# A change to a kernel

A Trainium2 kernel in raw Bass. Each change is traced through the code before it is run; then its result is given, and at the end why.

## The inputs

From the reference program:

~~~python
D_MODEL = 1024
BATCH = 1
SEQ = 512
DEPTH = 2
DEC_BATCH = 8
DEC_SEQ = 8
PAST_LEN = 1024
PAGE_SIZE = 128
D_A = D_MODEL // 2
CONV_W = 3
HD_B = 64
D_B = D_MODEL // 2
H_B = D_B // HD_B
R_W = 64
R_A = 64
R_G = 128
N_SHIFT = 3 * D_B + R_W + R_A + R_G
LNX_EPS = 64e-5
H_C = 4
DH_C = 64
Q_W = 2 * H_C * DH_C
K_W = 2 * H_C * DH_C
D_C = H_C * 2 * DH_C
SUBLN_EPS = 1e-5
Q_BLOCK = 128
N_IN = 3 * D_A + N_SHIFT + Q_W + K_W + D_C + 3 * D_MODEL
D_FF = 2816
NORM_EPS = 1e-6
kernel_name = 'hybrid_conv_rwkv7_diffattn_decoder_step'
~~~

The reference program's inputs, by name, type and shape:

~~~text
x_prompt: float32 [1, 512, 1024]
x_sample: float32 [8, 8, 1024]
cache_k: float32 [2, 80, 128, 8, 64]
cache_v: float32 [2, 80, 128, 4, 128]
state_wkv: float32 [2, 8, 8, 64, 64]
state_shift: float32 [2, 8, 1792]
state_conv: float32 [2, 8, 2, 512]
page_table: int32 [8, 8]
ffn1_norm: float32 [2, 1024]
ffn1_w_gate: float32 [2, 1024, 2816]
ffn1_w_up: float32 [2, 1024, 2816]
ffn1_w_down: float32 [2, 2816, 1024]
mix_norm: float32 [2, 1024]
w_in: float32 [2, 1024, 7936]
conv_w: float32 [2, 3, 512]
tm_mu: float32 [2, 1792]
w_up_w: float32 [2, 64, 512]
w0: float32 [2, 512]
a_up_w: float32 [2, 64, 512]
a0: float32 [2, 512]
g_up_w: float32 [2, 128, 512]
k_k: float32 [2, 512]
k_a: float32 [2, 512]
r_k: float32 [2, 8, 64]
lnx_w: float32 [2, 512]
lnx_b: float32 [2, 512]
lam_q1: float32 [2, 64]
lam_k1: float32 [2, 64]
lam_q2: float32 [2, 64]
lam_k2: float32 [2, 64]
subln_w: float32 [2, 128]
w_branch_a: float32 [2, 512, 1024]
w_branch_b: float32 [2, 512, 1024]
w_branch_c: float32 [2, 512, 1024]
w_out: float32 [2, 1024, 1024]
ffn2_norm: float32 [2, 1024]
ffn2_w_gate: float32 [2, 1024, 2816]
ffn2_w_up: float32 [2, 1024, 2816]
ffn2_w_down: float32 [2, 2816, 1024]
final_norm: float32 [1024]
~~~

## The kernel

This version passes the check below. Parts that the changes do not touch are left out, as marked.

~~~python
import math
from contextlib import ExitStack
import numpy as np
import concourse.bass as bass
from concourse import mybir
F32 = mybir.dt.float32
F32R = mybir.dt.float32r
I32 = mybir.dt.int32
ALU = mybir.AluOpType
ACT = mybir.ActivationFunctionType
AX = mybir.AxisListType
ds = bass.ds
# ... lines 13 to 17 left out
KF = FF // P
HF = KF // 2
# ... lines 20 to 27 left out
CZ = NSHIFT // P
# ... lines 29 to 40 left out
VEC = {}
# ... lines 42 to 81 left out
    first = np.where(tt < TP, tt % W == 0, tt % TS == 0)
# ... lines 83 to 86 left out
        e[r, m[r] % 2, (m[r] // 2) * TS + q[r]] = 1.0
    c["combine"] = e.reshape(P, -1)
    li = np.array([0.8 - 0.6 * math.exp(-0.3 * l) for l in range(L)])
    c["lam_init"] = np.broadcast_to(np.concatenate([li, 1.0 - li])[None, :], (P, 2 * L))
    return {k: np.ascontiguousarray(v, dtype=np.float32) for k, v in c.items()}
class Steps:
    def __init__(self, sem, stage, book, new):
        self.sem, self.stage, self.book, self.new = sem, stage, book, new
        self.n, self.per, self.it, self.start = 0, 0, None, 0
        self.credit = book.get((stage, "per"), 0)
    def loop(self, it):
        if self.it is None:
            self.start = self.n
        self.it, self.n = it, self.start
        self.per = self.book.get((self.stage, "per"), 0)
    def end(self, turns):
        per = self.n - self.start
        self.new[(self.stage, "per")] = per
        self.it, self.n = None, self.start + turns * per
    def did(self, ins, name=None):
        ins.then_inc(self.sem, 1)
        self.n += 1
        if name is not None:
            assert self.new.get((self.stage, name), self.n) == self.n, (self.stage, name)
            self.new[(self.stage, name)] = self.n
    def own(self, eng):
        v = self.credit + self.n
        if self.it is not None:
            v = self.it * self.per + v
        elif v == 0:
            return
        eng.wait_ge(self.sem, v)
    def at(self, name):
        return self.credit + self.book.get((self.stage, name), 1)
    def wait(self, eng, name, it=0):
        v = self.credit + self.book.get((self.stage, name), 1)
        per = self.book.get((self.stage, "per"), 0)
        if not isinstance(it, int) or it:
            v = it * per + v
        eng.wait_ge(self.sem, v)
class Weights:
    def __init__(self, core, steps, given):
        self.core = core
        self.A, self.V, self.Q = steps
        self.given = given
        self.order, self.place_of = [], {}
        self.loads = []
        self.landed = [0] * 5
        self.freed = [None] * 5
        self.sent = 0
        self.turn = 0
        self.next = {}
    def load(self, j, src):
        self.landed[j] += 1
        self.loads.append((j, src, self.freed[j]))
        return 16 * self.landed[j]
    def block(self, key, tile, j=None, count=0, made=None):
        self.place_of[key] = len(self.order)
        self.order.append((key, tile, j, count, made))
    def plain(self, key, src):
        j = self.turn % 4
        self.turn += 1
        count = self.load(j, src)
        self.freed[j] = f"lo{key}"
        self.block(key, self.core.raw_block[j][:, 0:src.shape[1], :], j, count)
    def send(self, sp, upto):
        core = self.core
        for n in range(self.sent, upto):
            j, src, free = self.loads[n]
            if n >= self.given:
                if free is not None:
                    sp.wait_ge(self.V.sem, self.V.at(free))
                sp.dma_start(core.raw_block[j][:, 0:src.shape[1], :], src).then_inc(core.block_in[j], 16)
        self.sent = upto
    def high(self, act):
        n = self.next.get("high", 0)
        if n == len(self.order):
            return
        self.next["high"] = n + 1
        key, tile, j, count, made = self.order[n]
# ... lines 167 to 173 stand in the diff
        self.A.did(act.activation(out, tile, ACT.Copy), f"hi{key}")
    def low(self, dve):
        n = self.next.get("low", 0)
        if n == len(self.order):
            return
        self.next["low"] = n + 1
        key, tile, j, count, made = self.order[n]
        hi, lo = (t[n % 3][:, 0:tile.shape[1], :] for t in (self.core.slot_hi, self.core.slot_lo))
        dve.wait_ge(self.A.sem, self.A.at(f"hi{key}"))
        self.V.did(dve.tensor_tensor(lo, tile, hi.bitcast(F32), ALU.subtract), f"lo{key}")
    def pieces(self, key):
        n = self.place_of[key]
        return self.core.slot_hi[n % 3], self.core.slot_lo[n % 3]
class Sevens:
    def __init__(self, core, weights, steps, tag, before):
        self.core, self.weights, self.tag, self.before = core, weights, tag, before
        self.A, self.V, self.Q, self.G = steps
        self.at = {}
    def pair(self, p, parity, left, right, plain=False):
        w, raw = self.weights, self.core.raw_block
        j22 = 3 + parity
        n11 = w.load(0, left[:, 0:4, :])
        n22 = w.load(j22, right[:, 4:8, :])
        n12 = w.load(1, right[:, 0:4, :])
        n21 = w.load(2, left[:, 4:8, :])
        if plain:
            w.freed[0], w.freed[1], w.freed[2], w.freed[j22] = (f"lo{n}_{p}" for n in ("B11", "B12", "B21", "B22"))
        else:
            w.freed[0], w.freed[1], w.freed[2], w.freed[j22] = f"t1_{p}", f"loT1_{p}", f"t4_{p}", f"loB22_{p}"
        self.at[p] = (n11, n12, n21, n22, j22)
    def block(self, p, name):
        w, core = self.weights, self.core
        n11, n12, n21, n22, j22 = self.at[p]
        key = f"{name}_{p}"
        if name == "B11":
            w.block(key, core.raw_block[0][:], 0, n11)
        elif name == "B12":
            w.block(key, core.raw_block[1][:], 1, n12)
        elif name == "B21":
            w.block(key, core.raw_block[2][:], 2, n21)
# ... lines 214 to 226 stand in the diff
            if p > first:
                self.block(p - 1, "T4")
                self.block(p - 1, "B22")
            for name in ("B21", "T2", "T1", "T3"):
                self.block(p, name)
    def plain_blocks(self, p):
        for name in ("B11", "B12", "B21", "B22"):
            self.block(p, name)
    def before_it(self, p):
        last = p - 2 if p == self.first + 1 else p - 1
        return last if last >= 0 else None
    def sums_t31(self, dve, p):
# ... lines 239 to 251 stand in the diff
        if self.before_it(p) is not None:
            dve.wait_ge(V.sem, V.at(f"loT4_{self.before_it(p)}"))
        dve.wait_ge(V.sem, V.at(f"t1_{p}"))
        V.did(dve.tensor_tensor(core.t2[:], core.raw_block[1][:], core.raw_block[j22][:], ALU.subtract), f"t2_{p}")
    def open_pair(self, dve, p):
        self.sums_t31(dve, p)
        self.sum_t2(dve, p)
    def scalar_first(self, act):
        for _ in range(2):
            self.weights.high(act)
    def vector_first(self, dve):
        for _ in range(2):
            self.weights.low(dve)
    def sum_t4(self, dve, p):
        core, V = self.core, self.V
        dve.wait_ge(core.block_in[2], self.at[p][2])
        dve.wait_ge(V.sem, V.at(f"loT2_{p}"))
        V.did(dve.tensor_tensor(core.t2[:], core.t2[:], core.raw_block[2][:], ALU.add), f"t4_{p}")
    def left(self, name):
        core = self.core
        if name[0] == "A":
            c0, t = 4 * (name[2] == "2"), slice(NH * (name[1] == "2"), NH * (name[1] == "2") + NH)
            return lambda c: (core.h_hi[:, c0 + c, t], core.h_lo[:, c0 + c, t])
        s = ("S2", "S4", "S3", "S1").index(name)
        return lambda c: (core.s_hi[:, s, c, :], core.s_lo[:, s, c, :])
    def product(self, pe, p, name, left, out, start, ready=None):
        core = self.core
        pe.wait_ge(self.V.sem, self.V.at(f"lo{name}_{p}"))
        w_hi, w_lo = self.weights.pieces(f"{name}_{p}")
        operand = self.left(left)
        for c in range(4):
            if ready is not None:
                ready(c)
            hi, lo = operand(c)
            pe.matmul(out, w_hi[:, c, :], hi, start=(start and c == 0), stop=False, skip_group_check=not start)
            pe.matmul(out, w_hi[:, c, :], lo, start=False, stop=False, skip_group_check=not start)
            mm = pe.matmul(out, w_lo[:, c, :], hi, start=False, stop=(c == 3), skip_group_check=not start)
        self.Q.did(mm, f"used{name}_{p}")
    def y(self, p):
        return self.core.E[1][:, p % 2, 0:NH]
    def x(self):
        return self.core.D[0][:, 0, 0:NH]
    def z(self):
        return self.core.D[0][:, 1, 0:NH]
    def p4(self, pe, p):
        pe.wait_ge(self.A.sem, self.A.at(f"u3_{p}"))
        self.product(pe, p, "T4", "A22", self.y(p), False)
    def p3(self, pe, p):
        pe.wait_ge(self.V.sem, self.V.at(f"c22_{p}"))
        self.product(pe, p, "B22", "S4", self.z(), False)
    def plain_pair(self, pe, p, given):
        core, V, tag = self.core, self.V, self.tag
        E, D = core.E[1], core.D[0]
        banks = ((E, "B11", 0), (D, "B12", 0), (E, "B21", 4), (D, "B22", 4))
        for n, (out, name, c0) in enumerate(banks):
            if name == "B12" and self.before is not None:
                pe.wait_ge(V.sem, V.at(self.before))
            if name == "B21":
                core.stat_pe(pe, tag, V, self.Q)
            pe.wait_ge(V.sem, V.at(f"lo{name}_{p}"))
            w_hi, w_lo = self.weights.pieces(f"{name}_{p}")
            for c in range(4):
                if not given:
                    pe.wait_ge(V.sem, V.at(f"{tag}lo{c0 + c}"))
                for half in range(2):
                    t, o = slice(half * NH, half * NH + NH), out[:, half, 0:NH]
                    pe.matmul(o, w_hi[:, c, :], core.h_hi[:, c0 + c, t], start=(c0 + c == 0), stop=False)
                    pe.matmul(o, w_hi[:, c, :], core.h_lo[:, c0 + c, t], start=False, stop=False)
                    mm = pe.matmul(o, w_lo[:, c, :], core.h_hi[:, c0 + c, t], start=False, stop=(c0 + c == KD - 1))
            self.Q.did(mm, f"used{name}_{p}")
    def turn(self, pe, p, before):
        V, tag = self.V, self.tag
        second = p == self.first + 1
        pe.wait_ge(V.sem, V.at(f"g2_{p - 1 if second else p - 2}"))
        self.product(pe, p, "B11", "A11", self.y(p), True)
        first = before != "pair"
        if not first:
            self.p4(pe, p - 1)
            self.p3(pe, p - 1)
            pe.wait_ge(V.sem, V.at(f"g1_{p - 1}"))
# ... lines 332 to 343 left out
        core, tag, ahead = self.core, self.tag, lambda: self.weights.high(act)
# ... lines 345 to 362 left out
        core, V, tag, p = self.core, self.V, self.tag, self.first
# ... lines 364 to 415 left out
class FeedForward(Sevens):
    def __init__(self, core, l, which, weights, steps, first, tag, next_tag, before, next_vec, last=False, own_vec=None):
        super().__init__(core, weights, steps, tag, before)
        self.l, self.first, self.next_tag, self.next_vec, self.last = l, first, next_tag, next_vec, last
        self.own_vec = own_vec
        tile = core.region(f"{which}{l}", core.r0)
        self.a_hi, self.a_lo = tile("a_hi", [P, HF, NT], F32R), tile("a_lo", [P, HF, NT], F32R)
# ... lines 423 to 430 left out
        self.parts = ((0, 4), (4, 8), (8, HF))
        cols = lambda f: slice(f * P, (f + 1) * P)
        for h in range(2):
            p0 = first + h * HF
            for q in range(HF):
                f = h * HF + q
# ... lines 437 to 439 left out
            self.blocks(p0 + (h == 0), HF - (h == 0))
            for j, c in enumerate(ORDER):
                for b, (lo, hi) in enumerate(self.parts):
                    weights.plain(self.down(h, j, b), wd[:, h * HF + lo:h * HF + hi, cols(c)])
                    if j == b == 0:
                        self.block(p0 + HF - 1, "T4")
                        self.block(p0 + HF - 1, "B22")
        self.sends = len(weights.loads)
        self.after = f"ev{tag}1_{KD - 1}"
# ... lines 449 to 452 left out
    def down_block(self, pe, h, j, b):
        out = self.core.D[1 - j % 2]
        lo, hi = self.parts[b]
        key = self.down(h, j, b)
        V = self.V
        if b == 0:
            if j >= 2:
                pe.wait_ge(V.sem, V.at(f"ev{self.tag}{h}_{j - 2}"))
            elif j == 1:
                pe.wait_ge(V.sem, V.at(f"c12_{self.first + h * HF + HF - 1}"))
            elif h == 1:
                pe.wait_ge(V.sem, V.at(f"ev{self.tag}0_{KD - 2}"))
        pe.wait_ge(V.sem, V.at(f"lo{key}"))
        w_hi, w_lo = self.weights.pieces(key)
        for c in range(lo, hi):
            if j == 0:
                pe.wait_ge(V.sem, V.at(f"{self.tag}a{h}_{c}"))
            for half in range(2):
# ... lines 471 to 473 left out
                mm = pe.matmul(o, w_lo[:, c - lo, :], self.a_hi[:, c, t], start=False, stop=(c == HF - 1))
        self.Q.did(mm, f"used{key}")
    def tensor(self, pe):
        core = self.core
        for h in range(2):
            p0 = self.first + h * HF
            for q in range(HF):
# ... lines 481 to 484 left out
            for j in range(KD):
                for b in range(3):
                    self.down_block(pe, h, j, b)
                    if j == b == 0:
                        self.p4(pe, p0 + HF - 1)
                        self.p3(pe, p0 + HF - 1)
# ... lines 491 to 495 left out
    def high(self, act, h, q):
        p = self.first + h * HF + q
        act.wait_ge(self.V.sem, self.V.at(f"prod_{p}"))
        self.A.did(act.activation(self.a_hi[:, q, :], self.prod[:], ACT.Copy), f"ah_{p}")
    def scalar(self, act, carried):
        core, ahead = self.core, lambda: self.weights.high(act)
        for h in range(2):
            p0 = self.first + h * HF
            for q in range(HF):
# ... lines 505 to 530 left out
            for j in range(KD):
                for b in range(3):
# ... lines 533 to 535 left out
                    if j == 0 and b == 1:
                        self.high(act, h, HF - 1)
# ... lines 538 to 544 left out
        core, c = self.core, ORDER[j]
# ... lines 546 to 549 left out
    def times_up(self, dve, h, q):
        p = self.first + h * HF + q
# ... lines 552 to 555 left out
        self.V.did(dve.tensor_tensor(self.prod[:], self.up[:], self.sil[:], ALU.mult), f"prod_{p}")
    def low(self, dve, h, q):
        p = self.first + h * HF + q
        dve.wait_ge(self.A.sem, self.A.at(f"ah_{p}"))
        self.V.did(dve.tensor_tensor(self.a_lo[:, q, :], self.prod[:], self.a_hi[:, q, :].bitcast(F32), ALU.subtract),
                   f"{self.tag}a{h}_{q}")
    def add_down(self, dve, h, j):
        core = self.core
        dve.wait_ge(self.Q.sem, self.Q.at(f"used{self.down(h, j, 2)}"))
        xs = core.x[:, ORDER[j], :].rearrange("p (b t) -> p b t", b=2)
        self.V.did(dve.scalar_tensor_tensor(xs, core.D[1 - j % 2][:, :, 0:NH], 0.5, xs, ALU.mult, ALU.add),
                   f"ev{self.tag}{h}_{j}")
    def vector(self, dve, carried, follow):
        core, V, ahead = self.core, self.V, lambda: self.weights.low(dve)
        r = core.rstd
        one, two = (slice(0, NH), slice(NH, NT))
        for h in range(2):
            p0 = self.first + h * HF
            for q in range(HF):
                p = p0 + q
                gate, last_gate = self.gate[p % 2], self.gate[1 - p % 2]
                if h == q == 0:
                    self.plain_dve(dve, carried, gate[:], self.up[:], False)
                    continue
                if q and p > self.first + 1:
                    self.sums_t31(dve, p)
                    ahead()
                    self.c22(dve, p - 1, self.up[:, two])
                    self.sum_t2(dve, p)
                    ahead()
                    self.g2(dve, p - 1, last_gate[:, two])
                    ahead()
                    self.c12(dve, p - 1, self.up[:, one])
                else:
                    ahead()
                self.sum_t4(dve, p)
                ahead()
                self.g1(dve, p, gate[:, one])
                ahead()
                dve.wait_ge(V.sem, V.at(f"g1_{p}"))
                V.did(dve.tensor_tensor(gate[:, one], gate[:, one], r[:, one], ALU.mult), f"g1r_{p}")
                ahead()
                if q:
                    self.times_up(dve, h, q - 1)
                ahead()
                if q:
                    self.low(dve, h, q - 1)
            ahead()
            self.c22(dve, p, self.up[:, two])
            ahead()
            self.g2(dve, p, self.gate[p % 2][:, two])
            ahead()
            self.c12(dve, p, self.up[:, one])
            for j in range(KD):
                for b in range(3):
                    if j == b == 0:
                        continue
                    if b == 0:
                        self.add_down(dve, h, j - 1)
                    if (j, b) == (KD - 1, 2) and h == 0:
                        self.open_pair(dve, p + 1)
                    ahead()
                    if j == 0 and b == 1:
                        self.times_up(dve, h, HF - 1)
                        self.low(dve, h, HF - 1)
                    if h == 1 and j and b == 1 and not self.last:
                        core.tail_low(dve, ORDER[j - 1], self.A, V, self.next_tag, self.next_vec)
                    if h == 1 and j and b == 2:
                        core.tail_acc(dve, j - 1, self.A, V, self.next_tag)
                        if j >= 3 and j % 2 and not self.last:
                            core.sums_lo(dve, j // 2 - 1, self.A, V, self.next_tag)
            if h == 0:
                self.add_down(dve, h, KD - 1)
        self.add_down(dve, 1, KD - 1)
        if not self.last:
            core.tail_low(dve, ORDER[KD - 1], self.A, V, self.next_tag, self.next_vec)
        ahead()
        core.tail_acc(dve, KD - 1, self.A, V, self.next_tag)
    def pool(self, pool, carried):
        core = self.core
# ... lines 636 to 644 stand in the diff
            for q in range(4):
                core.sums(pool, q, self.A, self.G, self.next_tag)
class Project(Sevens):
    def __init__(self, core, l, runs, dest, weights, steps, first, tag, before, spills):
        super().__init__(core, weights, steps, tag, before)
        self.l, self.first, self.dest, self.spills, self.next_tag = l, first, dest, spills, None
        tile = core.region(f"project{l}", core.r0)
        self.s1, self.u2, self.u3 = (tile(n, [P, NH]) for n in ("s1", "u2", "u3"))
        win = core.io["w_in"].rearrange("l (c p) n -> p (l c) n", p=P)[:, l * KD:(l + 1) * KD, :]
        tiles = [f + i for f, n in runs for i in range(n)]
        self.pairs = len(tiles) // 2
        for q in range(self.pairs):
            left, right = (win[:, :, c * P:(c + 1) * P] for c in tiles[2 * q:2 * q + 2])
            self.pair(first + q, q % 2, left, right, q == 0)
        self.plain_blocks(first)
        self.blocks(first + 1, self.pairs - 1)
        self.block(first + self.pairs - 1, "T4")
        self.block(first + self.pairs - 1, "B22")
        self.sends = len(weights.loads)
    def sync(self, sp):
        core, V = self.core, self.V
        self.weights.send(sp, self.weights.sent + 8)
        sp.wait_ge(V.sem, V.at(f"{self.tag}acc{KD - 1}"))
        sp.dma_start(core.x_d, core.x[:]).then_inc(core.spilled, 16)
        self.weights.send(sp, self.sends)
        last = self.first + self.pairs - 1
        sp.wait_ge(V.sem, V.at(f"loB22_{last}"))
        sp.wait_ge(V.sem, V.at(f"loT1_{last}"))
        for s in range(2):
            sp.dma_start(core.raw[s][:], core.gate_tile(self.l, s)).then_inc(core.w_loaded[s], 16)
        for s in range(2):
            sp.wait_ge(core.w_loaded[s], 16)
        sp.wait_ge(core.spilled, 16 * self.spills)
    def tensor(self, pe):
        self.plain_pair(pe, self.first, False)
        for p in range(self.first + 1, self.first + self.pairs):
            self.turn(pe, p, f"c12_{self.first}" if p == self.first + 1 else "pair")
        self.p4(pe, self.first + self.pairs - 1)
        self.p3(pe, self.first + self.pairs - 1)
    def scalar(self, act, carried):
        ahead = lambda: self.weights.high(act)
        self.plain_act(act, carried, None)
        for p in range(self.first + 1, self.first + self.pairs):
            later = p > self.first + 1
            ahead()
            if later:
                self.copy_u3(act, p - 1)
            ahead()
            self.copy_s1(act, p)
            ahead()
            if later:
                ahead()
            ahead()
            self.copy_u2(act, p)
            ahead()
            if later:
                ahead()
        self.copy_u3(act, p)
    def tile(self, p, s):
        return self.dest[:, 2 * (p - self.first) + s, :]
    def vector(self, dve, carried, follow):
        V, ahead = self.V, lambda: self.weights.low(dve)
        r = self.core.rstd
        one, two = (slice(0, NH), slice(NH, NT))
        def scale(p, s, t):
            out = self.tile(p, s)[:, t]
            V.did(dve.tensor_tensor(out, out, r[:, t], ALU.mult))
        self.plain_dve(dve, carried, self.tile(self.first, 0), self.tile(self.first, 1), True)
        for p in range(self.first + 1, self.first + self.pairs):
            later = p > self.first + 1
            if later:
                self.sums_t31(dve, p)
                ahead()
                self.c22(dve, p - 1, self.tile(p - 1, 1)[:, two])
                self.sum_t2(dve, p)
                ahead()
                self.g2(dve, p - 1, self.tile(p - 1, 0)[:, two])
                ahead()
                self.c12(dve, p - 1, self.tile(p - 1, 1)[:, one])
            else:
                ahead()
            self.sum_t4(dve, p)
            ahead()
            self.g1(dve, p, self.tile(p, 0)[:, one])
            ahead()
            dve.wait_ge(V.sem, V.at(f"g1_{p}"))
            scale(p, 0, one)
            ahead()
            if later:
                dve.wait_ge(V.sem, V.at(f"c12_{p - 1}"))
                scale(p - 1, 1, slice(0, NT))
            ahead()
        self.c22(dve, p, self.tile(p, 1)[:, two])
        self.g2(dve, p, self.tile(p, 0)[:, two])
        self.c12(dve, p, self.tile(p, 1)[:, one])
# ... lines 740 to 746 stand in the diff
        self.y, self.y_hi, self.y_lo, self.m_hi, self.m_lo = y, y_hi, y_lo, m_hi, m_lo
        self.A, self.V, self.Q, self.G = steps
        self.gates = [tile(f"gate{i}", [P, 3, NT]) for i in range(3)]
        self.part, self.acc = tile("part", [P, NT]), tile("acc", [P, NT])
        self.next_tag, self.next_vec = next_tag, next_vec
        self.branches = 3 * KD
        wb = [core.io[f"w_branch_{b}"].rearrange("l (c p) n -> p (l c) n", p=P)[:, l * CB:(l + 1) * CB, :] for b in "abc"]
        wo = core.io["w_out"].rearrange("l (c p) n -> p (l c) n", p=P)[:, l * KD:(l + 1) * KD, :]
        self.sends = []
        for n in range(self.branches):
            weights.plain(f"br{n}", wb[n % 3][:, :, n // 3 * P:(n // 3 + 1) * P])
            self.sends.append(len(weights.loads))
        for j, c in enumerate(ORDER):
            for b in range(2):
                weights.plain(f"out{j}_{b}", wo[:, 4 * b:4 * b + 4, c * P:(c + 1) * P])
        self.sends.append(len(weights.loads))
        self.after = f"evm{KD - 2}"
        self.tag = "merge"
    def sync(self, sp):
        core, V = self.core, self.V
        for n in range(self.branches):
            self.weights.send(sp, self.sends[n])
            if n == 6:
                sp.dma_start(core.x[:], core.x_d).then_inc(core.spilled, 16)
        self.weights.send(sp, self.sends[-1])
    def products(self, pe, key, hi, lo, out, first, last, ready):
        pe.wait_ge(self.V.sem, self.V.at(f"lo{key}"))
        w_hi, w_lo = self.weights.pieces(key)
        for c in range(4):
            if ready is not None:
                ready(c)
            for half in range(2):
                t, o = slice(half * NH, half * NH + NH), out[:, half, 0:NH]
                pe.matmul(o, w_hi[:, c, :], hi[:, c, t], start=(first and c == 0), stop=False)
                pe.matmul(o, w_hi[:, c, :], lo[:, c, t], start=False, stop=False)
                mm = pe.matmul(o, w_lo[:, c, :], hi[:, c, t], start=False, stop=(last and c == 3))
        self.Q.did(mm, f"used{key}")
    def tensor(self, pe):
        core, V = self.core, self.V
        for n in range(self.branches):
            b = n % 3
            r = slice(b * CB, (b + 1) * CB)
            if n >= 2:
                pe.wait_ge(V.sem, V.at(f"evb{n - 2}"))
            self.products(pe, f"br{n}", self.y_hi[:, r, :], self.y_lo[:, r, :], core.D[n % 2], True, True,
                          (lambda i, b=b: pe.wait_ge(V.sem, V.at(f"ylo{b * CB + i}"))) if n < 3 else None)
        for j in range(KD):
            pe.wait_ge(V.sem, V.at(f"evb{self.branches - 2 + j}" if j < 2 else f"evm{j - 2}"))
            for b in range(2):
                r = slice(4 * b, 4 * b + 4)
                self.products(pe, f"out{j}_{b}", self.m_hi[:, r, :], self.m_lo[:, r, :], core.D[j % 2], b == 0, b == 1,
                              (lambda i, b=b: pe.wait_ge(V.sem, V.at(f"mlo{4 * b + i}"))) if j == 0 else None)
    def scalar(self, act, carried):
        core, A, V = self.core, self.A, self.V
        ahead = lambda: self.weights.high(act)
        def round_y(b):
            for c in range(b * CB, (b + 1) * CB):
                A.did(act.activation(self.y_hi[:, c, :], self.y[:, c, :], ACT.Copy), f"yhi{c}")
        def open_gates(c):
            act.wait_ge(core.gates_in[c % 3], 16 * (c // 3) + 16)
            A.did(act.activation(self.gates[c % 3][:], self.gates[c % 3][:], ACT.Sigmoid), f"open{c}")
        open_gates(0)
        for n in range(self.branches):
            ahead()
            if n == 0:
                round_y(2)
            if n % 3 == 2:
                c = n // 3
                act.wait_ge(V.sem, V.at(f"acc{c}"))
                A.did(act.activation(self.m_hi[:, c, :], self.acc[:], ACT.Copy), f"mhi{c}")
                if c + 3 < KD:
                    self.gates_for(act, c + 3)
            elif n < self.branches - 3 and n % 3 == 1:
                open_gates(n // 3 + 1)
        for j in range(KD):
            for b in range(2):
                ahead()
                if b == 0 and j >= 1:
                    self.end_act(act, j - 1)
                if b == 1 and j >= 3 and j % 2:
# ... lines 827 to 830 left out
        core, c = self.core, ORDER[j]
# ... lines 832 to 835 left out
        core = self.core
# ... lines 837 to 846 left out
    def rest_y(self, dve, b):
        for c in range(b * CB, (b + 1) * CB):
            dve.wait_ge(self.A.sem, self.A.at(f"yhi{c}"))
            self.V.did(dve.tensor_tensor(self.y_lo[:, c, :], self.y[:, c, :], self.y_hi[:, c, :].bitcast(F32), ALU.subtract),
# ... lines 851 to 856 left out
    def vector(self, dve, carried, follow):
        core, A, V, Q = self.core, self.A, self.V, self.Q
# ... lines 859 to 875 left out
        def rest(n):
            c, b = divmod(n, 3)
            if b == 2:
                dve.wait_ge(A.sem, A.at(f"mhi{c}"))
                V.did(dve.tensor_tensor(self.m_lo[:, c, :], self.acc[:], self.m_hi[:, c, :].bitcast(F32), ALU.subtract),
# ... lines 881 to 895 left out
        for j in range(KD):
            for b in range(2):
# ... lines 898 to 902 left out
                elif b == 0:
                    add_out(j - 1)
                    core.tail_low(dve, ORDER[j - 1], A, V, self.next_tag, self.next_vec)
                elif j:
# ... lines 907 to 916 left out
class Core:
    def __init__(self, nc, ctx, io, book):
# ... lines 919 to 937 left out
        self.block_in = [sem(f"block_in{j}") for j in range(5)]
        self.spilled, self.gates_in = sem("spilled"), [sem(f"gates_in{i}") for i in range(3)]
        every = [self.w_hi, self.w_split, self.mm_done, self.part_hi, self.part_lo, self.pe_steps, self.act_steps,
                 self.dve_steps, self.pool_steps, self.pe_turns, self.act_turns, self.dve_turns, self.pool_turns,
                 *self.w_loaded, *self.evac, *self.loads, *self.stores, *self.f_loaded, self.f_hi, self.f_lo, self.f_done,
                 self.f_out, *self.f_stored, self.spilled, *self.gates_in, *self.block_in]
# ... lines 944 to 946 left out
        at = BASE
# ... lines 948 to 963 left out
        at = BASE + 5120
# ... lines 965 to 970 left out
        self.raw = [fixed(f"raw{s}", [P, KD, P]) for s in range(2)]
# ... lines 972 to 978 left out
        self.raw_block = [spot("block11", 0), spot("block12", 2), spot("block21", 1), spot("block22a", 3),
# ... lines 980 to 983 left out
        self.t2, self.t3 = spot("sum2", 10), spot("sum3", 11)
# ... lines 985 to 1002 left out
        tile.at = here
# ... lines 1004 to 1013 left out
    def load_w(self, sp, k, s, src):
        sp.wait_ge(self.w_split, 2 * k + s + 1)
        sp.dma_start(self.raw[s][:, 0:src.shape[1], :], src).then_inc(self.w_loaded[s], 16)
    def given(self, pool, sems):
        for i, (sem, n) in enumerate(sems):
# ... lines 1019 to 1022 left out
    def split_hi(self, act, k, s, n=KD):
        act.wait_ge(self.w_loaded[s], 16 * k + 16)
        act.wait_ge(self.mm_done, 2 * k + s + 1)
        act.activation(self.whi[s][:, 0:n, :], self.raw[s][:, 0:n, :], ACT.Copy).then_inc(self.w_hi, 1)
    def split_lo(self, dve, k, s, n=KD):
        dve.wait_ge(self.w_hi, 2 * k + s + 1)
        dve.tensor_tensor(self.wlo[s][:, 0:n, :], self.raw[s][:, 0:n, :], self.whi[s][:, 0:n, :].bitcast(F32), ALU.subtract)\
# ... lines 1030 to 1046 left out
    def fill_load(self, sp, k, src):
        if k >= 2:
            sp.wait_ge(self.f_lo, k - 1)
        sp.dma_start(self.raw[k % 2][:], src).then_inc(self.f_loaded[k % 2], 16)
    def fill_hi(self, act, k):
# ... lines 1052 to 1054 left out
        act.activation(self.whi[k % 2][:], self.raw[k % 2][:], ACT.Copy).then_inc(self.f_hi, 1)
    def fill_lo(self, dve, k):
        dve.wait_ge(self.f_hi, k + 1)
        dve.tensor_tensor(self.wlo[k % 2][:], self.raw[k % 2][:], self.whi[k % 2][:].bitcast(F32), ALU.subtract)\
# ... lines 1059 to 1095 left out
    def chase(eng, split, segments):
        k0 = 0
        for n, (pairs, unroll, finish, enter, *written) in enumerate(segments):
            last = n == len(segments) - 1
            turns = pairs // unroll - last
# ... lines 1101 to 1111 left out
            elif turns:
                with eng.Fori(0, turns) as i:
                    turn(i)
            if last:
                turn(pairs // unroll - 1, True)
            k0 += pairs
# ... lines 1118 to 1121 left out
    def sums(self, pool, q, A, G, tag):
# ... lines 1123 to 1126 left out
        G.did(pool.tensor_tensor(s(2), s(0), s(2), ALU.subtract), f"{tag}s3{q}")
        pool.wait_ge(G.sem, G.at(f"{tag}s3{q}"))
        G.did(pool.tensor_tensor(s(0), s(0), s(3), ALU.subtract), f"{tag}s2{q}")
# ... lines 1130 to 1134 left out
    def sums_lo(self, dve, q, A, V, tag):
        dve.wait_ge(A.sem, A.at(f"{tag}shi{q}"))
        V.did(dve.tensor_tensor(self.s_lo[:, :, q, :], self.s_raw[:, :, q, :], self.s_hi[:, :, q, :].bitcast(F32), ALU.subtract), f"{tag}slo{q}")
    def tail_act(self, act, j, c, A, V, tag, vec, plain=False):
# ... lines 1139 to 1146 left out
    def tail_low(self, dve, c, A, V, tag, vec):
        one = lambda t: t[:, c, :]
        dve.wait_ge(A.sem, A.at(f"{tag}hi{c}"))
        V.did(dve.scalar_tensor_tensor(one(self.h_lo), one(self.x), vec[:, c:c + 1], one(self.h_hi).bitcast(F32),
                                       ALU.mult, ALU.subtract), f"{tag}lo{c}")
# ... lines 1152 to 1174 left out
    def dense(self, name, make, given=0):
# ... lines 1176 to 1179 left out
        with nc.Block() as block:
            @block.gpsimd
            def _(pool):
                self.given(pool, [(self.block_in[j], 16) for j in range(given)])
# ... lines 1184 to 1203 left out
    def setup(self):
# ... lines 1205 to 1211 left out
        A, V, Q, G = self.stage_steps("setup")
# ... lines 1213 to 1217 left out
        def first_weights(sp):
            left, right = (rows_of(n)[:, 0:KD, 0:P] for n in ("ffn1_w_gate", "ffn1_w_up"))
            sp.dma_start(self.raw_block[0][:], left[:, 0:4, :]).then_inc(self.w_loaded[0], 16)
            sp.dma_start(self.raw_block[3][:], right[:, 4:8, :]).then_inc(self.w_loaded[1], 16)
            sp.dma_start(self.raw_block[1][:], right[:, 0:4, :]).then_inc(self.w_loaded[0], 16)
            sp.dma_start(self.raw_block[2][:], left[:, 4:8, :]).then_inc(self.w_loaded[1], 16)
# ... lines 1224 to 1227 left out
        with nc.Block() as block:
# ... lines 1229 to 1301 left out
            def _(dve):
# ... lines 1303 to 1323 left out
                V.did(dve.tensor_tensor(lrow[:], lexp[:, L:2 * L], lexp[:, 0:L], ALU.subtract), "diff")
                V.own(dve)
                V.did(dve.tensor_tensor(lrow[:], lrow[:], self.lam_init[0:1, 0:L], ALU.subtract), "lam")
# ... lines 1327 to 1337 left out
        at = [a for lo, hi in ((12, 24), (32, 36))
              for a in range(self.r0 + lo * KB, self.r0 + hi * KB - 4 * DB + 1, 4 * DB)]
# ... lines 1340 to 1343 left out
        A, V, Q, G = self.stage_steps("prompt")
# ... lines 1345 to 1626 left out
    def sample_attention(self, l, proj, y, vtok, tile):
        nc, io = self.nc, self.io
        A, V, Q, G = self.stage_steps("sample")
# ... lines 1630 to 1637 left out
        at = tile("at", [P, (NPG + 1) * HC * TS])
# ... lines 1639 to 1653 left out
        with nc.Block() as block:
            @block.sync
            def _(sp):
# ... lines 1657 to 1664 left out
                for b in range(NB):
                    if b == 1:
                        page[b] = self.page_numbers(sp, b, pool_n)
                    elif b >= 2:
# ... lines 1669 to 1676 left out
                for s in range(2):
                    sp.dma_start(self.raw[s][:], win[:, ds(l * KD, KD), (COL_Z + s) * P:(COL_Z + s + 1) * P])\
# ... lines 1679 to 1694 left out
            def _(pe):
                def turn_keys(b):
                    s = b % 2
                    pe.wait_ge(kload[s], 16 * NPG * (b // 2 + 1))
                    for n in range(2 * CB):
# ... lines 1700 to 1702 left out
                        elif b:
# ... lines 1704 to 1760 left out
            def _(act):
# ... lines 1762 to 1779 left out
                for b in range(NB):
# ... lines 1781 to 1785 left out
                    else:
                        for s in range(2):
                            act.wait_ge(self.w_loaded[s], 16)
                            act.activation(self.whi[s][:], self.raw[s][:], ACT.Copy).then_inc(self.w_hi, 1)
# ... lines 1790 to 1821 left out
            def _(dve):
# ... lines 1823 to 1832 left out
                for b in range(NB):
# ... lines 1834 to 1852 left out
                    else:
                        for s in range(2):
                            dve.wait_ge(self.w_hi, s + 1)
                            dve.tensor_tensor(self.wlo[s][:], self.raw[s][:], self.whi[s][:].bitcast(F32), ALU.subtract)
# ... lines 1857 to 1869 left out
    def project_shifted(self, l, z, last, tile):
        nc, io, ev = self.nc, self.io, self.evac
        A, V, Q, G = self.stage_steps("z")
# ... lines 1873 to 1875 left out
        pairs, mu0 = CZ // 2, VEC["tm_mu"][0]
        with nc.Block() as block:
# ... lines 1878 to 1883 left out
            def _(sp):
                sp.dma_start(rows_in[:], io["state_shift"].rearrange("l b n -> (l b) n")[ds(l * NB, NB), :])\
                  .then_inc(self.loads[0], 16)
                with sp.Fori(0, pairs - 1) as k:
                    for s in range(2):
                        self.load_w(sp, k + 1, s, win[:, ds(l * KD, KD), ds((k * 2 + (COL_Z + 2 + s)) * P, P)])
                for s in range(2):
                    self.load_w(sp, pairs, s, self.gate_tile(l, FILL_PROMPT + s))
                for s in range(2):
                    sp.wait_ge(self.w_loaded[s], 16 * (pairs + 1))
            @block.tensor
            def _(pe):
# ... lines 1896 to 1902 left out
                with pe.Fori(0, pairs - 1) as k:
# ... lines 1904 to 1906 left out
            def _(act):
                Q.wait(act, "state")
                A.did(act.activation(state[:].rearrange("p c b -> p (c b)"), self.E[0][:, 0, 0:CZ * NB], ACT.Copy), "state")
                self.chase(act, lambda k, s: self.split_hi(act, k, s), [(pairs, 1, lambda k, j, _, s: None, None)])
            @block.vector
            def _(dve):
                def shift(k, j, _, s):
# ... lines 1914 to 1926 left out
                    step(dve.tensor_tensor(d[:, 1:TP], zc[:, 0:TP - 1], zc[:, 1:TP], ALU.subtract))
                    step(dve.tensor_scalar(d[:, 0:1], zc[:, 0:1], -1.0, None, ALU.mult))
                    step(dve.tensor_tensor(dsm[:, :, 1:TS], zs[:, :, 0:TS - 1], zs[:, :, 1:TS], ALU.subtract))
                    step(dve.tensor_tensor(dsm[:, :, 0:1], state[:, ds(c, 1), :].rearrange("p a (b o) -> p (a b) o", o=1),
                                           zs[:, :, 0:1], ALU.subtract))
# ... lines 1932 to 1935 left out
                self.chase(dve, lambda k, s: self.split_lo(dve, k, s), [(pairs, 1, shift, None)])
    def recurrence(self, l, z, y, last, rows_out, tile):
        nc, io = self.nc, self.io
        A, V, Q, G = self.stage_steps("rwkv")
# ... lines 1940 to 1966 left out
        first, fills, per = FILL_PROMPT, 3 * KD - FILL_PROMPT, (3 * KD - FILL_PROMPT) // CB
# ... lines 1968 to 1986 left out
        with nc.Block() as block:
            @block.sync
            def _(sp):
# ... lines 1990 to 1999 left out
                for s, n in enumerate("ab"):
                    rows = io[f"w_branch_{n}"].rearrange("l (c p) n -> p (l c) n", p=P)
                    sp.dma_start(self.raw_block[s][:], rows[:, ds(l * CB, CB), 0:P]).then_inc(self.w_loaded[s], 16)
# ... lines 2003 to 2008 left out
            def _(pe):
# ... lines 2010 to 2017 left out
                for p in range(CB):
# ... lines 2019 to 2039 left out
                    for w in range(NW):
# ... lines 2041 to 2050 left out
                        elif w == 0:
# ... lines 2052 to 2161 left out
            def _(act):
# ... lines 2163 to 2182 left out
                for p in range(CB):
# ... lines 2184 to 2221 left out
                    for w in range(NW - 1):
# ... lines 2223 to 2230 left out
                        elif w in (1, 2):
# ... lines 2232 to 2236 left out
                        elif w in (3, 4, 5) and p + 1 < CB:
# ... lines 2238 to 2279 left out
            def _(dve):
# ... lines 2281 to 2290 left out
                for p in range(CB):
# ... lines 2292 to 2303 left out
                    Vt.did(dve.tensor_tensor(lw[:], cum[:], lw[:], ALU.subtract), "before")
# ... lines 2305 to 2337 left out
                    for j in range(1, 6):
# ... lines 2339 to 2348 left out
                        elif j == 2:
# ... lines 2350 to 2447 left out
        A, V, Q, G = self.stage_steps("final")
# ... lines 2449 to 2589 left out
~~~

## The check

Each version is built for the chip and then run in the instruction-level simulator with its race detector on. The run must end, and the outputs must be finite and agree with the reference within bounds. A version can fail by a data race, a semaphore race, a deadlock, NaN or inf, wrong values, a read of memory that it has not written, or a refusal by the build. The simulator fills memory that was never written with NaN and refuses most reads of bytes that still belong to an earlier tile.

## Change 1, to the kernel above

~~~diff
--- before.py
+++ after.py
@@ -167,7 +167,8 @@
         if j is not None:
             act.wait_ge(self.core.block_in[j], count)
         if made is not None:
-            act.wait_ge(self.V.sem, self.V.at(made))
+            maker, name = made
+            act.wait_ge(maker.sem, maker.at(name))
         if n >= 3:
             act.wait_ge(self.Q.sem, self.Q.at(f"used{self.order[n - 3][0]}"))
         out = self.core.slot_hi[n % 3][:, 0:tile.shape[1], :]
@@ -214,13 +215,13 @@
         elif name == "B22":
             w.block(key, core.raw_block[j22][:], j22, n22)
         elif name == "T1":
-            w.block(key, core.raw_block[1][:], made=f"t1_{p}")
+            w.block(key, core.raw_block[1][:], made=(self.V, f"t1_{p}"))
         elif name == "T2":
-            w.block(key, core.t2[:], made=f"t2_{p}")
+            w.block(key, core.t2[:], made=(self.V, f"t2_{p}"))
         elif name == "T3":
-            w.block(key, core.t3[:], made=f"t3_{p}")
+            w.block(key, core.t3[:], made=(self.G, f"t3_{p}"))
         else:
-            w.block(key, core.t2[:], made=f"t4_{p}")
+            w.block(key, core.t2[:], made=(self.V, f"t4_{p}"))
     def blocks(self, first, count):
         for p in range(first, first + count):
             self.block(p, "B11")
@@ -239,13 +240,17 @@
         core, V = self.core, self.V
         n11, n12, n21, n22, j22 = self.at[p]
         raw = core.raw_block
-        dve.wait_ge(core.block_in[1], n12)
         dve.wait_ge(core.block_in[j22], n22)
+        dve.wait_ge(core.block_in[0], n11)
+        dve.wait_ge(self.G.sem, self.G.at(f"t3_{p}"))
+        V.did(dve.tensor_tensor(raw[1][:], raw[1][:], raw[0][:], ALU.subtract), f"t1_{p}")
+    def sum_t3(self, pool, p):
+        core, (n11, n12, n21, n22, j22) = self.core, self.at[p]
+        pool.wait_ge(core.block_in[1], n12)
+        pool.wait_ge(core.block_in[j22], n22)
         if self.before_it(p) is not None:
-            dve.wait_ge(V.sem, V.at(f"loT3_{self.before_it(p)}"))
-        V.did(dve.tensor_tensor(core.t3[:], raw[j22][:], raw[1][:], ALU.subtract), f"t3_{p}")
-        dve.wait_ge(core.block_in[0], n11)
-        V.did(dve.tensor_tensor(raw[1][:], raw[1][:], raw[0][:], ALU.subtract), f"t1_{p}")
+            pool.wait_ge(self.V.sem, self.V.at(f"loT3_{self.before_it(p)}"))
+        self.G.did(pool.tensor_tensor(core.t3[:], core.raw_block[j22][:], core.raw_block[1][:], ALU.subtract), f"t3_{p}")
     def sum_t2(self, dve, p):
         core, V = self.core, self.V
         j22 = self.at[p][4]
@@ -636,9 +641,12 @@
         if not carried:
             for q in range(4):
                 core.sums(pool, q, self.A, self.G, self.tag)
+        self.sum_t3(pool, self.first + 1)
         for p in range(self.first, self.first + 2 * HF):
             if p == self.first:
                 pool.wait_ge(self.V.sem, self.V.at(f"{self.tag}rstd1"))
+            elif p + 1 < self.first + 2 * HF:
+                self.sum_t3(pool, p + 1)
             pool.wait_ge(self.A.sem, self.A.at(f"silu_{p}"))
             self.G.did(pool.tensor_tensor(self.sil[:], self.sil[:], core.rstd[:], ALU.mult), f"gr_{p}")
         if not self.last:
@@ -740,7 +748,8 @@
         V.own(dve)
         scale(p, 1, slice(0, NT))
     def pool(self, pool, carried):
-        pass
+        for p in range(self.first + 1, self.first + self.pairs):
+            self.sum_t3(pool, p)
 class Merge:
     def __init__(self, core, l, y, y_hi, y_lo, m_hi, m_lo, tile, weights, steps, next_tag, next_vec):
         self.core, self.l, self.weights = core, l, weights
~~~

### Trace

1. The hunks in order.
 - `Weights.high`: `made` becomes a pair (Steps, name), waited for on ACT.
 - `Sevens.block`: T1, T2 and T4 name `self.V`; T3 names `self.G`. Tiles are `raw_block[1]`, `t2`, `t3`.
 - `sums_t31`: DVE loses the t3 subtraction, the `block_in[1]` wait and the `loT3` wait. It keeps `block_in[j22]` and `block_in[0]` and gains a wait for G `t3_{p}`. New `sum_t3` runs on Pool: waits for `block_in[1]`, `block_in[j22]` and `loT3_{before}`, then writes `core.t3`.
 - `FeedForward.pool`: `sum_t3(first+1)` before the loop; inside it `sum_t3(p+1)` before the `silu_{p}` wait and `gr_{p}`.
 - `Project.pool`: `sum_t3` for each pair after the first.

2. Is every `made` consumer adapted? Printed calls of `block` pass a pair for T1 to T4, and the other calls pass none. `low` unpacks `made` but does not use it. The unpacking `maker, name = made` is sound.

3. Is the Pool operation legal? `t3`, `raw_block[j22]` and `raw_block[1]` are SBUF spots that DMA fills or DVE reads; no PSUM is named. A two-input subtract is already used on Pool in `sums`. The Trainium skill's GPSIMD page bars PSUM, which is not named here, and the passing `sums` already issues such a subtract of SBUF tiles on Pool, so this operation is allowed.

4. Is `t3` written while the old T3 is still read? Pool waits for `loT3_{before_it(p)}`, and `low` waits for `hiT3` on ACT before its subtraction, so both readers are done. For p = first+1 the previous user is pair first-1, because pair `first` is plain and has no T3; `before_it` gives p-2. Closed for writes to `t3`.

5. Does t1 overwrite `raw_block[1]` under Pool's read? DVE issues `dve.wait_ge(self.G.sem, self.G.at(f"t3_{p}"))` first, and Pool had waited for `block_in[1]`, so the removed DVE wait is covered through Pool. The new load of `raw_block[j22]` waits for `loB22_{p}`. That follows `loT3_{p}` in block order, which follows `hiT3_{p}`, which waits for Pool's t3. No race there.

6. Does `low` of T3 see Pool's data? It waits for ACT's `hiT3_{p}`, and ACT waited for G `t3_{p}`. The chain is complete.

7. Pool order in FeedForward, with KF = 2816/128 = 22 and HF = 11. First trips: t3(first+1), `rstd1` wait, silu wait, `gr_first`; then t3(first+2), silu wait, `gr_{first+1}`. Trip p = first+10: t3(first+11), silu wait, `gr_{first+10}`. Last trip p = first+21: the condition is false, so only `gr`.

8. Middle trip, p = first+4: can t3(first+5) hold back `gr_{first+4}` in a circle? `times_up` for q = 4 stands in DVE's turn of pair first+5, after that turn's own `sums_t31(first+5)`, which needs the same loads. The load of `raw_block[1]` for pair first+5 waits for `loT1_{first+4}`. The passing order already had t3 of that pair ahead of `times_up` on DVE. No new circular dependence inside a half.

9. Trip p = first+10 crosses the half boundary. Pair first+11 is the first pair of h = 1. What must arrive before Pool passes `pool.wait_ge(core.block_in[1], n12)`? The constructor loops over h: the eleven pairs, then `for j, c in enumerate(ORDER)` with three `weights.plain` each, which is 8 * 3 = 24 down loads for h = 0. Pair construction is in omitted lines 437 to 439, inside `for q in range(HF)`, so pair first+11 is made in h = 1, after those 24. `send` issues loads in list order, and each waits for the `lo` of the block that last used its buffer.

10. Plain loads rotate with `j = self.turn % 4`: six of the 24 go to `raw_block[1]`. The last of them is one of the final four down loads (index 20 to 23). The load of `raw_block[1]` for first+11 has `free` equal to the `lo` name of that block. So Pool's wait needs DVE to split a down block of index 20 or more, in j = 6 or 7.

11. How far does DVE get without `gr_{first+10}`? In the down section at `j == 0 and b == 1` it runs `self.times_up(dve, h, HF - 1)`, then `self.low(dve, h, HF - 1)`. The product is `self.up * self.sil`, and `sil` is the tile Pool scales in place as `gr_{first+10}`. The waits of `times_up` are in omitted lines 552 to 555. The scaled `sil` is an operand of `prod_{p}`, and the version above passes with its race detector on, so some wait there must cover `gr_{p}`.

12. Could ordering allow DVE to have run far ahead with weight splits before that point? `high` waits for `used` of block n-3, so splitting runs at most three blocks ahead of PE. PE, in down block j = 0, b = 2, waits for `{tag}a0_{c}` with c up to 10, and `a0_10` is the `low` after `times_up(HF-1)`. PE therefore finishes at most down block 1, and no block near index 20 can be split. DVE's program order says the same: `ahead()` calls for j = 6 and 7 follow the blocked instruction.

13. The cycle: Pool waits in `sum_t3(first+11)` for `block_in[1]`; SP waits to send down loads and then that pair, for `lo` steps of down blocks; DVE waits in `times_up` of pair first+10 for `gr_{first+10}`; that instruction stands behind Pool's wait in Pool's own stream. The skill describes GPSIMD's queue as strict FIFO, and a blocked wait on the sequencer lets nothing later pass. Before the change t3 of first+11 was in `open_pair`, placed at `(j, b) == (KD - 1, 2)`, long after `times_up(HF-1)`.

14. Could the other waits release it? The book of step counts changes only values, not order. Loads marked `given` are only the first few of a stage, far from pair first+11. Nothing else increments `block_in[1]`.

15. Project: Pool runs only `sum_t3` for first+1 onward, with nothing behind that DVE needs besides t3. Each waits for loads freed by the previous pair's splits and for `loT3` of the previous pair, all before DVE's `sums_t31(p)` or in ACT/DVE look-ahead. No cycle there.

16. Weighing: races on `t3` and the raw blocks are closed by the G `t3_{p}` wait and the `loT3` wait. The half-boundary cycle does not depend on timing and occurs in the first FeedForward stage, at pair 10 to 11. The one unprinted link is `times_up`'s wait for `gr`, forced by the data it reads. The forecast is a hang there.

Verdict before the run: it deadlocks (chance of passing: 4 in 100).

### Result

The version deadlocked.

~~~text
DeadlockException: Deadlock detected!
simulate(): machine quiescent with 18 timeline(s) still parked — deadlock:
  Core 0: SP waits for DVE, DVE waits for PL, PL waits for SP.
  The program has branches, so an instruction said to be still to come may never run.
  Core 0: SP is stuck at I-742 (DMACopy, kernel.py:159): dve_steps (Sem111) is 187 and must be >= 190. DVE I-7291 (TensorTensor, kernel.py:561) would add 1, but comes 1 instruction after I-7290, where DVE is stuck; 2419 more instructions would add to it.
  Core 0: DVE is stuck at I-7290 (EventSemaphore, just before kernel.py:561): pool_steps (Sem112) is 36 and must be >= 38. PL I-503 (TensorTensor, kernel.py:253) would add 1, but comes 1 instruction after I-502, 
~~~

## Trying a fix

Step 13 found it. DVE's `pool_steps` is 36: 16 for `sums`, ten t3, ten `gr`. Steps 37 and 38 are `t3_{first+11}` (PL I-503, kernel.py:253) and `gr_{first+10}`. SP's 187 against 190 is a `dve_steps` count. The message is cut after I-502.

~~~diff
--- before.py
+++ after.py
@@ -646,8 +646,10 @@
             if p == self.first:
                 pool.wait_ge(self.V.sem, self.V.at(f"{self.tag}rstd1"))
-            elif p + 1 < self.first + 2 * HF:
+            elif p + 1 < self.first + 2 * HF and p + 1 != self.first + HF:
                 self.sum_t3(pool, p + 1)
             pool.wait_ge(self.A.sem, self.A.at(f"silu_{p}"))
             self.G.did(pool.tensor_tensor(self.sil[:], self.sil[:], core.rstd[:], ALU.mult), f"gr_{p}")
+            if p + 1 == self.first + HF:
+                self.sum_t3(pool, p + 1)
         if not self.last:
             for q in range(4):
~~~

At the half boundary `gr_{first+10}` now precedes t3, so DVE can run the down section and free the buffers before `open_pair` needs t3. Other pairs keep t3 first, because `g2` of the previous pair follows `sums_t31` and `silu` likely needs it. Names and totals of G steps stay; two counts swap. The risk is a fault in a later stage or in omitted waits that the hang hid; the printed chains look closed. Chance of passing: 86 in 100.

The patched version passed the check.

The run confirms that the hang is gone and no second fault lay behind it in the check; the patched version was not run on a chip. The patch cures the fault and gives up only t3's lead over `gr_{first+10}`, once per call of `FeedForward.pool`. The cause's "16 for `sums`" rests partly on left-out lines, since only two of that method's steps are printed. The forecast's `silu` remark is likewise a guess. `Project.pool` needs no such mend, as it issues no `gr`.

## Why change 1 failed

The rule is from the code and the message: a wait must not precede, on its own queue, the increment it depends on. Before the change DVE's own program order protected these lines, because `open_pair` stood after `times_up` in one stream. A chip would hang too, since the Trainium skill lists unsatisfiable semaphore waits as a hang cause; that was not run.

The trace in hindsight. The forecast was right, and by the real cause; steps 10 to 13 decided it. At least three details are false, and none changes the verdict. Step 9 says that each load waits for the `lo` of the block that last used its buffer, but `Sevens.pair` sets `w.freed[0]` to `t1_{p}` and `w.freed[2]` to `t4_{p}` for a pair that is not plain; `raw_block[1]`, which the argument uses, is freed by a `lo` step. Step 15 says that each t3 in Project waits for loads freed by the previous pair's splits, but `j22 = 3 + parity` alternates, so from pair first+2 on the load of `raw_block[j22]` waits for `loB22_{p-2}`, a split of the pair before the previous one. Step 16 calls the `gr` wait the one unprinted link, but the place of pair construction, in left-out lines 437 to 439, is another. Step 11 inferred the `gr` wait inside `times_up`, which stands in left-out lines, and the message confirms it. Step 9's place of pair construction fits SP's stall at the `send` copy and the pass of the patched version, which moves one call at that boundary.

To carry over. When work moves to another engine's in-order stream, list what each moved wait depends on, through other engines and loads too, and check that none of it needs an increment now queued behind that wait. Where the stream looks ahead, check the phase boundaries apart from the middle, because the order of loads changes there.
